# A change to a kernel

A Trainium2 kernel in Tile. Each change is traced through the code before it is run; then its result is given, and at the end why.

## The inputs

From the reference program:

~~~python
D_MODEL = 2048
BATCH = 1
SEQ = 256
DEPTH = 2
N_META = 16
N_MIXERS = 2
N_RWKV = (DEPTH + 1) // 2
N_GLA = DEPTH // 2
D_FF = 4 * D_MODEL
NORM_EPS = 1e-6
RW_HEAD = 64
RW_HEADS = D_MODEL // RW_HEAD
RW_DECAY_LORA = 96
RW_AAA_LORA = 96
RW_MV_LORA = 64
RW_GATE_LORA = 256
RW_GN_EPS = 64e-5
GLA_HEADS = 4
GLA_DK = D_MODEL // 2
GLA_DV = D_MODEL
GLA_HK = GLA_DK // GLA_HEADS
GLA_HV = GLA_DV // GLA_HEADS
GLA_GATE_LORA = 16
GLA_TAU = 16.0
GLA_CHUNK = 64
GLA_HEAD_EPS = 1e-5
GLA_IN = 2 * GLA_DK + 2 * GLA_DV + GLA_GATE_LORA
kernel_name = 'meta_rwkv7_gla_sqrelu_hybrid'
_drawn_inputs = setup_inputs
def setup_inputs(seed: int = 0) -> dict:
    key = jax.random.key(seed)
    ks = iter(jax.random.split(key, 48))
    f32 = jnp.float32
    D = D_MODEL
    def nrm(shape, scale):
        return jax.random.normal(next(ks), shape, f32) * scale
    def unif(shape, lo, hi):
        return jax.random.uniform(next(ks), shape, f32, lo, hi)
    return {
        'x': nrm((BATCH, SEQ, D), 1.0),
        'meta': nrm((N_META, D), 1.0),
        'norm_mix': 1.0 + nrm((DEPTH, D), 0.05),
        'norm_mlp': 1.0 + nrm((DEPTH, D), 0.05),
        'norm_f': 1.0 + nrm((D,), 0.05),
        'mlp_w1': nrm((DEPTH, D, D_FF), D ** -0.5),
        'mlp_w2': nrm((DEPTH, D_FF, D), D_FF ** -0.5),
        'rw_mix': unif((N_RWKV, 6, D), 0.0, 1.0),
        'rw_w_rkv': nrm((N_RWKV, 3, D, D), D ** -0.5),
        'rw_w0': unif((N_RWKV, D), -6.0, -0.5),
        'rw_w1': nrm((N_RWKV, D, RW_DECAY_LORA), D ** -0.5),
        'rw_w2': nrm((N_RWKV, RW_DECAY_LORA, D), 0.5 * RW_DECAY_LORA ** -0.5),
        'rw_a0': nrm((N_RWKV, D), 0.1),
        'rw_a1': nrm((N_RWKV, D, RW_AAA_LORA), D ** -0.5),
        'rw_a2': nrm((N_RWKV, RW_AAA_LORA, D), RW_AAA_LORA ** -0.5),
        'rw_v0': nrm((N_RWKV - 1, D), 0.1),
        'rw_v1': nrm((N_RWKV - 1, D, RW_MV_LORA), D ** -0.5),
        'rw_v2': nrm((N_RWKV - 1, RW_MV_LORA, D), RW_MV_LORA ** -0.5),
        'rw_g1': nrm((N_RWKV, D, RW_GATE_LORA), D ** -0.5),
        'rw_g2': nrm((N_RWKV, RW_GATE_LORA, D), RW_GATE_LORA ** -0.5),
        'rw_k_k': 0.85 + nrm((N_RWKV, D), 0.05),
        'rw_k_a': 1.0 + nrm((N_RWKV, D), 0.05),
        'rw_r_k': nrm((N_RWKV, RW_HEADS, RW_HEAD), 0.1),
        'rw_ln_w': 1.0 + nrm((N_RWKV, D), 0.05),
        'rw_ln_b': nrm((N_RWKV, D), 0.01),
        'rw_w_o': nrm((N_RWKV, D, D), D ** -0.5),
        'gla_w_in': nrm((N_GLA, D, GLA_IN), D ** -0.5),
        'gla_w_a2': nrm((N_GLA, GLA_GATE_LORA, GLA_DK), GLA_GATE_LORA ** -0.5),
        'gla_b_a': nrm((N_GLA, GLA_DK), 0.1),
        'gla_gn_w': 1.0 + nrm((N_GLA, GLA_DV), 0.05),
        'gla_w_o': nrm((N_GLA, GLA_DV, D), GLA_DV ** -0.5),
    }
def setup_inputs(seed=0):
    import zlib
    import numpy as np
    out = dict(_drawn_inputs(seed))
    spreads = {}
    factors = {'rw_w1': 3.741, 'rw_w2': 3.787, 'rw_ln_b': 8.0, 'gla_b_a': 3.003, 'gla_gn_w': 3.212}
    for name, (base, spread) in spreads.items():
        noise = np.random.default_rng([zlib.crc32(name.encode()), seed]).standard_normal(out[name].shape)
        drawn = base * np.exp(spread * noise) if base else spread * noise
        out[name] = __import__('jax').numpy.asarray(drawn.astype(out[name].dtype))
    for name, factor in factors.items():
        out[name] = (out[name] * factor).astype(out[name].dtype)
    return out
~~~

## The kernel

This version passes the check below. Parts that the changes do not touch are left out, as marked.

~~~python
from contextlib import ExitStack
import numpy as np
import concourse.bass as bass
import concourse.tile as tile
from concourse import mybir
from concourse._compat import with_exitstack
F32 = mybir.dt.float32
F32R = mybir.dt.float32r
AF = mybir.ActivationFunctionType
ALU = mybir.AluOpType
AX = mybir.AxisListType
PSUM = bass.MemoryType.PSUM
DRAM = bass.MemoryType.DRAM
P = 128
D = 2048
KT = D // P
NMETA = 16
SEQ = 256
T = NMETA + SEQ
TQ = 320
FF = 4 * D
NHB = FF // D
HEAD = 64
NG = 4
C = 64
NC4 = 4
DECAY = float(np.exp(-0.5))
NORM_EPS = 1e-6
GN_EPS = 64e-5
HK = 256
HV = 512
GH = 4
TAU = 16.0
HEAD_EPS = 1e-5
VEC = ["norm_mix0", "norm_mix1", "norm_mlp0", "norm_mlp1", "norm_f", "mix0", "mix1", "mix2", "mix3",
       "mix4", "mix5", "w0", "a0", "k_k", "k_a", "r_k", "ln_w", "ln_b", "gn_w"]
VI = {n: i for i, n in enumerate(VEC)}
class Kern:
    def __init__(self, ctx, tc, ap):
        self.ctx, self.tc, self.nc, self.ap = ctx, tc, tc.nc, ap
        self.cp = ctx.enter_context(tc.tile_pool(name="cp", bufs=1))
        self.wp = ctx.enter_context(tc.tile_pool(name="wp", bufs=1))
        self.ps = ctx.enter_context(tc.tile_pool(name="ps", bufs=1, space=PSUM))
        self.dp = ctx.enter_context(tc.tile_pool(name="dp", bufs=1, space=DRAM))
        self.uid = 0
        self.hp = ctx.enter_context(tc.tile_pool(name="hp", bufs=1))
        self.xp = ctx.enter_context(tc.tile_pool(name="xp", bufs=1))
        self.hres = self.t(self.hp, [P, KT, T], "hres")
        self.raw_bufs, self.hi_bufs = 3, 2
        self.split_parts = 1
    def nm(self, s):
        self.uid += 1
        return f"{s}_{self.uid}"
    def t(self, pool, shape, tag, bufs=1, dt=F32):
        return pool.tile(shape, dt, tag=tag, bufs=bufs, name=self.nm(tag))
    def xs(self, pool):
        if pool is not self.xp:
            return [self.t(pool, [P, 2, T], "x", KT, F32R) for _ in range(KT)]
        pairs = [self.t(pool, [P, 4, T], "x", KT // 2, F32R) for _ in range(KT // 2)]
        return [p[:, 2 * i : 2 * i + 2] for p in pairs for i in range(2)]
    def pt(self, tag, bufs):
        return self.ps.tile([P, 512], F32, tag=tag, bufs=bufs, name=self.nm(tag))
    def pj(self):
        return self.pt("pj", 2)
    def pm(self):
        return self.pt("pm", 1)
    def ptr(self):
        return self.pt("pt", 2)
    def pry(self):
        return self.pt("pry", 1)
    def pu(self):
        return self.pt("pu", 2)
    def vec(self, name, j):
        c = VI[name] * KT + j
        return self.vecs[:, c : c + 1]
    def consts(self):
# ... lines 77 to 80 left out
        self.bones = self.cst[:, 128:256]
# ... lines 82 to 96 left out
        for e in (NORM_EPS, GN_EPS, HEAD_EPS):
            x = self.t(self.cp, [P, 1], f"eps{len(self.eps)}")
            nc.vector.memset(x, e)
            self.eps[e] = x
    def wload(self, src, prio=2000):
        nc = self.nc
        with self.tc.high_priority(offset=prio) if prio else ExitStack():
# ... lines 104 to 113 left out
        return hi, lo
    def mm3(self, out, hi, lo, ws, xh, xl, first, last):
        nc = self.nc
        nc.tensor.matmul(out, hi[:, ws], xh, start=first, stop=False)
        nc.tensor.matmul(out, hi[:, ws], xl, start=False, stop=False)
        nc.tensor.matmul(out, lo[:, ws], xh, start=False, stop=last)
    def proj(self, srcs, x, n, off=0, bank=None):
        ps = bank() if bank else self.pj()
        nk = 8 * len(srcs)
        for i, s in enumerate(srcs):
            hi, lo = self.wload(s)
            for j in range(8):
                kt = 8 * i + j
                xt = x[kt]
                self.mm3(ps[:, :n], hi, lo, slice(j * P, (j + 1) * P), xt[:, 0, off : off + n],
                         xt[:, 1, off : off + n], kt == 0, kt == nk - 1)
        return ps[:, :n]
# ... lines 131 to 143 left out
    def joined(self, pool, halves):
        nc = self.nc
        a, b = halves
        c = self.t(pool, [P, SEQ], "cj", 2)
        nc.scalar.copy(c, b)
        nc.vector.tensor_tensor(out=c, in0=a, in1=c, op=ALU.add)
        return c
    def addto(self, h, halves):
        for a in halves:
            self.nc.vector.tensor_tensor(out=h, in0=a, in1=h, op=ALU.add)
    def proj32(self, srcs, x, n):
        nc = self.nc
        ps = self.pj()
        for i, s in enumerate(srcs):
            with self.tc.high_priority(offset=2000):
                raw = self.t(self.wp, [P, 1024], "raw", self.raw_bufs)
                nc.sync.dma_start(raw, s)
            for j in range(8):
                kt = 8 * i + j
                nc.tensor.matmul(ps[:, :n], raw[:, j * P : (j + 1) * P], x(kt), start=kt == 0, stop=kt == 8 * len(srcs) - 1)
        return ps[:, :n]
    def rstd_from(self, pool, ss, n, scale, eps, tag, bufs=1):
        nc = self.nc
        r = self.t(pool, [P, n], tag, bufs)
        nc.scalar.activation(r, ss, AF.Ln, scale=scale, bias=self.eps[eps])
        nc.scalar.activation(r, r, AF.Exp, scale=-0.5)
        return r
    def prep(self, tmp, kt, h, gname, xt, acc, n):
        nc = self.nc
        g = self.vec(gname, kt)
        nc.scalar.mul(xt[:, 0, :n], h, g)
        nc.vector.scalar_tensor_tensor(out=xt[:, 1, :n], in0=h, scalar=g, in1=xt[:, 0, :n].bitcast(F32),
                                       op0=ALU.mult, op1=ALU.subtract)
        self.sqacc(tmp, kt, h, acc, n)
    def sqacc(self, tmp, kt, h, acc, n, bufs=1):
        nc = self.nc
        if kt == 0:
            nc.scalar.activation(acc[:, :n], h, AF.Square)
        else:
            sq = self.t(tmp, [P, T], "sq", bufs)
            nc.scalar.activation(sq[:, :n], h, AF.Square)
            nc.vector.tensor_tensor(out=acc[:, :n], in0=acc[:, :n], in1=sq[:, :n], op=ALU.add)
    def accstd(self, pool, acc, n, tag="acc", bufs=1):
        ss = self.pm()
        self.nc.tensor.matmul(ss[:, :n], self.ones, acc[:, :n], start=True, stop=True)
        return self.rstd_from(pool, ss[:, :n], n, 1.0 / D, NORM_EPS, tag, bufs)
    def mlp(self, layer, x, rstd, hres, off, done):
# ... lines 191 to 193 left out
        with ExitStack() as es:
            hp = es.enter_context(tc.tile_pool(name=f"hid{layer}", bufs=1, side="right", reuse_waits="tile"))
# ... lines 196 to 209 left out
            def down(b, hid):
                for f in range(KT):
                    src = [w2[f, 2 * b + i] for i in range(2)]
                    self.addto(hres[:, f, off:], self.projw(src, hid) if n == SEQ else [self.proj(src, hid, n)])
                    if b == NHB - 1:
                        done(f)
# ... lines 216 to 221 left out
    def rwkv(self, done):
        nc, tc, ap = self.nc, self.tc, self.ap
        tt = lambda o, a, b, op=ALU.mult: nc.vector.tensor_tensor(out=o, in0=a, in1=b, op=op)
        hres = self.hres
        outer = ExitStack()
        rp = outer.enter_context(tc.tile_pool(name="rw", bufs=1, reuse_waits="tile"))
# ... lines 228 to 230 left out
        rr = [self.t(rp, [P, T], f"r{i}") for i in range(KT)]
        WC = self.t(rp, [P, KT, NC4], "WC")
        early = ExitStack()
        ep = early.enter_context(tc.tile_pool(name="early", bufs=1, side="right", reuse_waits="tile"))
        early2 = ExitStack()
        e2 = early2.enter_context(tc.tile_pool(name="early2", bufs=1, side="right", reuse_waits="tile"))
# ... lines 237 to 256 left out
        def mixed(o, kt, i):
            nc.vector.scalar_tensor_tensor(out=o, in0=d[:, kt], scalar=self.vec(f"mix{i}", kt), in1=hnp[:, kt, 1:],
                                           op0=ALU.mult, op1=ALU.add)
        def hl(mt, xm):
            nc.scalar.copy(mt[:, 0], xm)
            tt(mt[:, 1], xm, mt[:, 0].bitcast(F32), ALU.subtract)
        def mix1(i, mt, kt):
            xm = self.t(e2, [P, T], "xm", 2)
            mixed(xm, kt, i)
            hl(mt, xm)
        def mix(i, pool):
            out = [self.t(pool, [P, 2, T], "x", KT, F32R) for _ in range(KT)]
            for kt in range(KT):
                mix1(i, out[kt], kt)
            return out
        def mix32(i, pool):
            x = [self.t(pool, [P, 2, T], "x", KT) for _ in range(KT // 2)]
            for kt in range(KT):
                mixed(x[kt // 2][:, kt % 2], kt, i)
            return lambda kt: x[kt // 2][:, kt % 2]
# ... lines 277 to 279 left out
        NR = KT // 2
# ... lines 281 to 286 left out
        for kt in range(KT):
# ... lines 288 to 293 left out
            hl(xr[kt], xm)
            hi, lo = self.wload(ap["w_r0"][kt], 0)
            for f in range(NR):
                self.mm3(pss[f], hi, lo, slice(f * P, f * P + P), xr[kt][:, 0], xr[kt][:, 1], kt == 0, kt == KT - 1)
        for kt in range(KT):
            tt(d[:, kt], hnp[:, kt, :T], hnp[:, kt, 1:], ALU.subtract)
        for f in range(NR):
            nc.scalar.copy(rr[f], pss[f])
        xw = mix32(1, ep)
        xa = mix32(4, ep)
        tc.keep_in_program_order(nc.scalar.preload_act_table_set("sigmoid_and_others"))
        for f in (NR, NR + 1):
            nc.scalar.copy(rr[f], self.proj(pair(wr, f), xr, T))
        tw = self.t(e2, [P, T], "tw")
        nc.scalar.activation(tw, self.proj32(pair(lw, 0), xw, T), AF.Tanh)
        ta = self.t(e2, [P, T], "ta")
        nc.scalar.copy(ta, self.proj32(pair(lw, 1), xa, T))
        def lora(f):
            l2 = self.t(e2, [96, 2, P], "l2", 2)
            nc.sync.dma_start(l2, ap["lora2"][f])
            st = self.t(ep, [P, 2, T], "ca", 2)
            zw, za = self.pm(), self.pry()
            nc.tensor.matmul(zw[:, :T], l2[:, 0], tw[:96], start=True, stop=True)
            nc.tensor.matmul(za[:, :T], l2[:, 1], ta[:96], start=True, stop=True)
            sg = self.t(ep, [P, T], "iW", 2)
            nc.scalar.activation(sg, zw[:, :T], AF.Sigmoid, bias=self.vec("w0", f))
            nc.scalar.activation(st[:, 1], za[:, :T], AF.Sigmoid, bias=self.vec("a0", f))
            nc.vector.tensor_tensor_scan(out=st[:, 0], data0=m64, data1=sg, initial=0.0, op0=ALU.mult, op1=ALU.add)
            nc.sync.dma_start(cad[f], st.rearrange("p a t -> p (a t)"))
        xg = mix32(5, ep)
        for f in range(NR + 2, KT):
            nc.scalar.copy(rr[f], self.proj(pair(wr, f), xr, T))
            if f == NR + 2:
                for i in range(2):
# ... lines 328 to 331 left out
        tc.keep_in_program_order(nc.scalar.preload_act_table_set("natural_log_exp_and_others"))
        five = lambda x: x[:, :TQ].rearrange("p (c t) -> p c t", c=5)
        bks, ars = ([self.t(ep, [P, 5, 2, C], n, 2) for _ in range(2)] for n in ("bk", "ar"))
        kks, iWs = ([self.t(ep, [P, TQ], n, 2) for _ in range(2)] for n in ("kk", "iW"))
# ... lines 336 to 340 left out
                nc.gpsimd.memset(x[:, T:], 0.0)
            nc.gpsimd.memset(kxs[i][:, :, T:], 0.0)
            nc.gpsimd.memset(Wfs[i][:, T + 1 :], 0.0)
            nc.gpsimd.memset(Wfs[i][:, 0:1], 1.0)
        left = ExitStack()
        slot = lambda tag, n: self.t(self.wp if tag in ("hi", "lo", "raw") else self.xp if tag == "x" else lp, [P, n], tag,
                                     dict(ring=2, hi=2, lo=2, raw=self.raw_bufs, x=KT // 2)[tag])
        order = [(c, g) for g in range(4) for c in range(2)] + [(c, g) for c in (2, 3) for g in range(4)]
        order += [(4, g) for g in range(4)]
        loaded = []
        def uload(c, g):
            t = slot("ring", 1024).rearrange("p (a f n) -> p a f n", a=2, f=4)
            for i, d in enumerate((bkd, ard)):
                nc.sync.dma_start(t[:, i], d[c][:, 4 * g : 4 * g + 4])
            return t
        def more():
            if order:
                loaded.append((uload(*order[0]), *order.pop(0)))
        for f in range(KT):
            r = rr[f]
            bk, ar, kk, iW, kx, Wf = (b[f % 2] for b in (bks, ars, kks, iWs, kxs, Wfs))
            W = Wf[:, 1:]
            ps = self.proj(pair(wk, f), xk, T, bank=self.ptr if f % 2 else None)
            ca = self.t(ep, [P, 2, T], "ca", 2)
            nc.sync.dma_start(ca.rearrange("p a t -> p (a t)"), cad[f])
            sq = self.t(ep, [P, T], "sq", 2)
            nc.scalar.activation(W[:, :T], ca[:, 0], AF.Exp, scale=-DECAY)
            nc.scalar.activation(iW[:, :T], ca[:, 0], AF.Exp, scale=DECAY)
            nc.scalar.mul(kk[:, :T], ps, self.vec("k_k", f))
            nc.scalar.activation(sq, kk[:, :T], AF.Square)
            kn = kx[:, 0, :T]
            nc.scalar.activation(kn, ca[:, 1], AF.Identity, scale=self.vec("k_a", f), bias=self.omka[:, f : f + 1])
            ss = self.pm()[:, :T]
            nc.tensor.matmul(ss, self.bones, sq, start=True, stop=True)
            nc.scalar.activation(sq, ss, AF.Ln, bias=self.tiny)
            nc.scalar.activation(sq, sq, AF.Exp, scale=-0.5)
            tt(kn, ps, kn)
            nc.vector.scalar_tensor_tensor(out=kk[:, :T], in0=sq, scalar=1e12, in1=kk[:, :T], op0=ALU.min, op1=ALU.mult)
            tt(ar[:, :, 0], five(kk), five(Wf))
            nc.scalar.copy(ar[:, :, 0, 0], kk[:, ::C])
            tt(kx[:, 1, :T], kk[:, :T], ca[:, 1])
            tt(bk.rearrange("p c s t -> p s c t"), kx.rearrange("p s (c t) -> p s c t", c=5),
# ... lines 383 to 387 left out
            nc.vector.scalar_tensor_tensor(out=r, in0=r, scalar=self.vec("r_k", f), in1=kn, op0=ALU.mult, op1=ALU.mult)
            nc.scalar.copy(WC[:, f], W[:, C - 1 : 4 * C : C])
            if f == 3:
                xv = self.xs(self.xp)
                for kt in range(KT):
                    mix1(3, xv[kt], kt)
                early2.close()
                lp = left.enter_context(tc.tile_pool(name="rec0", bufs=1, reuse_waits="tile"))
                AMs = [self.t(lp, [P, 32, P], f"AM{c}") for c in range(2)]
                more()
                more()
        early.close()
        rec = ExitStack()
        kp = rec.enter_context(tc.tile_pool(name="rec", bufs=1, side="right", reuse_waits="tile"))
        AMs += [self.t(kp, [P, 32, P], f"AM{c}") for c in range(2, NC4)]
        AMr = self.t(kp, [64, 32, 64], "AMr")
        TA, X, T2 = (self.t(kp, [P, 32, 32], n) for n in ("TA", "X", "T2"))
        X4 = self.t(kp, [64, 16, 32], "X4")
        sb = self.t(kp, [P, KT, HEAD], "S")
        amof = lambda c: AMs[c] if c < NC4 else AMr
        def scores(t, c, g, bank):
            n = C if c < NC4 else 32
            pv = [bank().rearrange("p (h m) -> p h m", h=4)[: 2 * n, :, : 2 * n] for _ in range(2)]
            for p in range(4):
                for q in range(2):
                    rows = slice(64 * q, 64 * q + 64)
                    ar = t[rows, 1, p].rearrange("p (s t) -> p s t", s=2)[:, :, :n]
                    for u in range(2):
                        nc.tensor.matmul(pv[q][n * u : n * u + n, p], t[rows, 0, p, C * u : C * u + n], ar,
                                         start=True, stop=True)
            pe(0.95)
            return lambda: mask(c, g, pv, n)
        def mask(c, g, pv, n):
            mk = self.maskA if c < NC4 else self.maskR
            for q in range(2):
                dve(0.73 if c < NC4 else 0.44)
                tt(amof(c)[:, 8 * g + q : 8 * g + 8 : 2], pv[q], mk.unsqueeze(1).to_broadcast([2 * n, 4, 2 * n]))
        upd = lambda n: self.t(kp, [P, 256], "upd", 1)[:, :n]
        cost = lambda n: 0.19 + 0.00103 * n
        clock = [0.0, 0.0]
        todo, slack = [], [0.6]
        def pe(us):
            clock[0] += us
            fill()
        def dve(us):
            clock[1] = max(clock) + us
        def fill(all=False):
            while todo:
                if todo[0][1] is None:
                    todo[0][1] = next(todo[0][0], "end")
                c = todo[0][1]
                if c == "end":
                    todo.pop(0)
                    continue
                if not all and clock[1] + c > clock[0] + slack[0]:
                    return
                clock[1] = max(clock[1], clock[0] - 2.0) + c
                todo[0][1] = None
        def eliminate(X, n, rows):
            k = rows.stop - rows.start
            x = X[rows]
            for s in range(1, n - 1):
                a, m = n - 1 - s, s
                yield cost(a * m)
                w = upd(a * m)[rows].rearrange("p (a b) -> p a b", a=a)
                tt(w, x[:, s + 1 : n, s : s + 1].to_broadcast([k, a, m]), x[:, s : s + 1, :m].to_broadcast([k, a, m]))
                yield cost(a * m)
                tt(x[:, s + 1 : n, :m], x[:, s + 1 : n, :m], w, ALU.add)
        def invert(i):
            bands = [(2 * i + a, b) for a in range(2) for b in range(2)]
            diag = lambda c, u: AMs[c][64 + 32 * u : 96 + 32 * u, :, 32 * u : 32 * u + 32]
            halves = (slice(0, 16), slice(16, 32))
            for b, (c, u) in enumerate(bands):
                nc.scalar.copy(TA[32 * b : 32 * b + 32], diag(c, u))
            for k in halves:
                yield 1.15
                nc.vector.transpose(X[:, k], TA.rearrange("p h t -> p t h")[:, k])
            nc.gpsimd.memset(X.rearrange("p a b -> p (a b)")[:, ::33], 1.0)
            yield from eliminate(X, 32, slice(0, P))
            for k in halves:
                yield 1.15
                nc.vector.transpose(T2.rearrange("p h s -> p s h")[:, k], X.rearrange("p t s -> p s t")[:, k])
            for k in halves:
                yield 1.15
                nc.vector.transpose(TA.rearrange("p h t -> p t h")[:, k], X[:, k])
            for b, (c, u) in enumerate(bands):
                nc.scalar.copy(diag(c, u), TA[32 * b : 32 * b + 32])
            nc.scalar.copy(X[64:96], T2[0:32])
        def invert_short():
            a = AMr[32:64, :, 0:16].rearrange("p h t -> p t h")
            yield 1.15
            nc.vector.transpose(X4[32:64], a)
            nc.gpsimd.memset(X4[32:64].rearrange("p a b -> p (a b)")[:, ::33], 1.0)
            yield from eliminate(X4, 16, slice(32, 64))
            yield 1.15
            nc.vector.transpose(a, X4[32:64])
        def merge1(i, banks):
            for a in range(2):
                am, t11, qs, pq = AMs[2 * i + a], (X, T2)[a], (TA, X)[a], banks[a]()
                for h in range(32):
                    o, k = 32 * (h % 4), 32 * (h // 4)
                    nc.tensor.matmul(pq[o : o + 32, k : k + 32], am[64:96, h, 32:64], t11[64:96, h], start=True, stop=True)
                for j in range(4):
                    nc.scalar.copy(qs[96:128, j::4], pq[32 * j : 32 * j + 32, :256].rearrange("p (h t) -> p h t", h=8))
        def merge2(i, banks):
            for a in range(2):
                am, qs, pq = AMs[2 * i + a], (TA, X)[a], banks[a]()
                for h in range(32):
                    o, k = 32 * (h % 4), 32 * (h // 4)
                    nc.tensor.matmul(pq[o : o + 32, k : k + 32], qs[96:128, h], am[96:128, h, 32:64], start=True, stop=True)
                for j in range(4):
                    nc.scalar.copy(am[64:96, j::4, 32:64], pq[32 * j : 32 * j + 32, :256].rearrange("p (h t) -> p h t", h=8))
        half = lambda x: x.rearrange("p (h v) -> p h v", h=8)
        uvs, ras, bkts, rys, BKz, ARz, pSs = {}, {}, {}, {}, {}, {}, {}
        def geom(c):
            full = c < NC4
            n = C if full else 32
            lo, up = slice(0, n), slice(n, 2 * n)
            return full, n, C if full else T - NC4 * C, amof(c), lo, up, (up, lo)
        def bload(z, c):
            BKz[z] = slot("ring", 1024).rearrange("p (f n) -> p f n", f=8)
            nc.sync.dma_start(BKz[z], bkd[c][:, 8 * z : 8 * z + 8])
        def aload(z, c):
            ARz[z, c] = slot("x", 1024).rearrange("p (f n) -> p f n", f=8)
            nc.sync.dma_start(ARz[z, c], ard[c][:, 8 * z : 8 * z + 8])
        def centre(z, c, tags):
            full, n, nr = geom(c)[:3]
            w = 2 * C if full else nr
            uv = [slot(tag, 1024).rearrange("p (h v) -> p h v", h=16) for tag in tags]
            for i, x in enumerate(uv):
                uvs[z, c + i] = x
            if not full:
                nc.gpsimd.memset(uv[0][: 2 * n], 0.0)
            pvs = [self.ptr() for _ in range(2)]
            for j, pv in enumerate(pvs):
                for p in range(4):
                    nc.tensor.matmul(pv[:w, p * P : p * P + P], hres[:, 8 * z + 4 * j + p, c * C : c * C + w], self.cent,
                                     start=True, stop=True)
            pe(1.95)
            for i, x in enumerate(uv):
                for j, pv in enumerate(pvs):
                    nc.scalar.copy(x[:nr, 8 * j : 8 * j + 8], half(pv[i * C : i * C + nr]))
        def keys(z, c):
            bkts[z] = slot("lo", 1024).rearrange("p (f n) -> p f n", f=8)
            for j in range(2):
                pb = self.ptr()
                for p in range(4):
                    nc.tensor.transpose(pb[:, p * P : p * P + P], BKz[z][:, 4 * j + p], self.ident)
                nc.scalar.copy(bkts[z][:, 4 * j : 4 * j + 4], pb.rearrange("p (f n) -> p f n", f=4))
            pe(1.05)
        def sides(z, c):
            full, n, nr, am, lo, up, at = geom(c)
            ra, uv = ras[z, c], uvs[z, c]
            nc.scalar.mul(uv[up, 0::2], ra[at[0]], -1.0)
            dve(0.65)
            nc.vector.tensor_scalar(out=uv[up, 1::2], in0=ra[at[1]], scalar1=-1.0, scalar2=None, op0=ALU.mult)
        def inner1(z, c, i):
            full, n, nr, am, lo, up, at = geom(c)
            nc.tensor.matmul(ras[z, c][at[i % 2], i // 2], am[:n, 16 * z + i, :n], uvs[z, c][:n, i], start=i < 2,
                             stop=c == 0 and i > 13)
        def inner(z, c):
            ras[z, c] = half(self.pj())
            for i in range(16):
                inner1(z, c, i)
            pe(1.0)
        def state(z, c):
            full, n, nr, am, lo, up, at = geom(c)
            AR, ra = ARz[z, c], ras[z, c]
            ry = rys[z, c] = half((self.pry if z else self.pm)())
            def a_part(p, q):
                rows = slice(64 * q, 64 * q + 64)
                nc.tensor.matmul(ra[at[q], p], AR[rows, p, :n], sb[rows, 8 * z + p], start=False, stop=p == 7)
            def r_part(p, q):
                rows = slice(64 * q, 64 * q + 64)
                nc.tensor.matmul(ry[rows, p, :nr], sb[rows, 8 * z + p], AR[rows, p, C : C + nr], start=p == 0, stop=False)
            if full:
                for p in range(8):
                    for q, part in ((0, a_part), (1, r_part), (1, a_part), (0, r_part)):
                        part(p, q)
            else:
                for part in (a_part, r_part):
                    for p in range(8):
                        for q in range(2):
                            part(p, q)
            pe(1.1)
            sides(z, c)
        def solve(z, c):
            full, n, nr, am, lo, up, at = geom(c)
            uv, pu = uvs[z, c], half(self.pu())
            nu = n if full else 16
            both = c < 3
            if c < NC4:
                ras[z, c + 1] = half(self.pj())
            for p in range(8):
                for i in (2 * p, 2 * p + 1):
                    o = n * (1 - i % 2)
                    nc.tensor.matmul(pu[o : o + nu, p], am[up, 16 * z + i, :nu], uv[up, i], start=True, stop=True)
                for i in (2 * p, 2 * p + 1) if both else ():
                    inner1(z, c + 1, i)
            pe(1.1)
            nc.scalar.copy(uv[n : n + nu, 0::2], pu[n : n + nu])
            dve(0.65)
            nc.vector.tensor_copy(uv[n : n + nu, 1::2], pu[0:nu])
            if c == 3:
                for i in range(16):
                    inner1(z, 4, i)
                pe(1.0)
        def learn(z, c):
            uv, pS = uvs[z, c], half(self.pu())
            for i in range(16):
                k = slice(64 * (i % 2), 64 * (i % 2) + 64)
                nc.tensor.matmul(pS[k, i // 2], bkts[z][:, i // 2, k], uv[:, i], start=i < 2, stop=i > 13)
            s, w = sb[:, 8 * z : 8 * z + 8], WC[:, 8 * z : 8 * z + 8, c].unsqueeze(2).to_broadcast([P, 8, HEAD])
            pe(1.05)
            if c:
                dve(0.69)
                tt(s, pS, s, ALU.add)
            dve(0.69)
            tt(s, s if c else pS, w)
        def emit(z, c):
            full, n, nr, am, lo, up, at = geom(c)
            uv, ry = uvs[z, c], rys[z, c] if c else half((self.pry if z else self.pm)())
            for i in range(16):
                k = slice(64 * (i % 2), 64 * (i % 2) + 64)
                nc.tensor.matmul(ry[k, i // 2, :nr], uv[: 2 * n, i], am[: 2 * n, 16 * z + i, n : n + nr],
                                 start=c == 0 and i < 2, stop=i > 13)
            pe(1.05)
            nc.scalar.copy(hres[:, 8 * z : 8 * z + 8, c * C : c * C + nr], ry[:, :, :nr])
        gw = lambda f: AMs[0 if f < 15 else 1].rearrange("p a b -> p (a b)")[:, f % 15 * T : f % 15 * T + T]
        g2s = {}
        def gate(f):
            if f % 4 == 0:
                g2s[f // 4] = slot("raw", 1024).rearrange("p (f i n) -> p f i n", f=4, i=2)
                nc.sync.dma_start(g2s[f // 4], ap["g2"][f : f + 4].rearrange("f p i n -> p f i n"))
            pg = self.ptr()[:, :T]
            for i in range(2):
                nc.tensor.matmul(pg, g2s[f // 4][:, f % 4, i], gs[i], start=i == 0, stop=i == 1)
            pe(1.0)
            nc.scalar.copy(gw(f), pg)
        def bonus(f):
            dve(0.5)
            nc.vector.scalar_tensor_tensor(out=rr[f], in0=rr[f], scalar=self.vec("ln_b", f), in1=gw(f), op0=ALU.add,
                                           op1=ALU.mult)
        yo = []
        ys = {}
        def variance(f):
            sq = ys[f] = self.t(kp, [P, T], "ysq", 5)
            nc.scalar.activation(sq, hres[:, f], AF.Square)
            va = self.pm()[:, :T]
            nc.tensor.matmul(va, self.bones, sq, start=True, stop=True)
            nc.scalar.activation(sq, va, AF.Ln, scale=1.0 / HEAD, bias=self.eps[GN_EPS])
            nc.scalar.activation(sq, sq, AF.Exp, scale=-0.5)
        def scaled(f):
            sq = ys[f]
            nc.vector.scalar_tensor_tensor(out=sq, in0=hres[:, f], scalar=self.vec("ln_w", f), in1=sq, op0=ALU.mult,
                                           op1=ALU.mult)
            nc.sync.dma_start(hres[:, f], ap["hT"][:, f])
            tt(sq, sq, gw(f))
            tt(sq, sq, rr[f], ALU.add)
            nc.scalar.copy(yo[f][:, 0], sq)
        def low(f):
            tt(yo[f][:, 1], ys[f], yo[f][:, 0].bitcast(F32), ALU.subtract)
        srcs = [s for f in range(KT) for s in pair(wv, f)] + [ap["rw_oK"][k] for k in range(KT)]
        weights = []
        def ahead():
            if srcs:
                weights.append(self.wload(srcs.pop(0)))
        def v_proj(f):
            ps = self.pj()[:, :T]
            for i in range(2):
                hi, lo = weights.pop(0)
                for j in range(8):
                    if j == 2 and (f, i) != (KT - 1, 1):
                        ahead()
                    kt = 8 * i + j
                    self.mm3(ps, hi, lo, slice(j * P, j * P + P), xv[kt][:, 0], xv[kt][:, 1], kt == 0, kt == KT - 1)
                    yield
            nc.scalar.copy(hres[:, f], ps)
        def unit():
            m = scores(*loaded.pop(0), self.pu if len(order) % 2 else self.ptr)
            more()
            return m
        self.split_parts = 2
        ahead()
        with tc.manual_schedule(engines={mybir.EngineType.PE, mybir.EngineType.DVE}):
            later, step, mstep = [], 0, None
            at = [16 * f + s for f in range(KT) for s in ((4, 9, 14) if f < 2 else (4, 12) if f in (2, 12, 13) else (12,) if 3 < f < 12 else ())]
            for f in range(KT):
                for _ in v_proj(f):
                    step += 1
                    pe(0.376)
                    if step % 8 == 3 and step < 16 * KT - 4:
                        dve(1.34)
                    for x in [x for x in later if x[0] <= step]:
                        later.remove(x)
                        x[1]()
                    if step in at:
                        later.append((step + 4, unit()))
                        if step == 44:
                            later.append((49, lambda: todo.append([invert(0), None])))
                    if step % 16 == (14 if f < 2 else 12):
                        rk = (self.pry if f % 2 else self.pm)()[:, :T]
                        nc.tensor.matmul(rk, self.bones, rr[f], start=True, stop=True)
                        pe(0.66)
                        later.append((16 * f + 21, lambda f=f, rk=rk: (dve(0.44), tt(rr[f], rk, hres[:, f]))))
                    if step > 50 and not todo and mstep is None:
                        mstep = step + 18
                    if step == mstep:
                        merge1(0, (self.ptr, self.ptr))
                        pe(1.4)
                    if mstep and step == mstep + 4:
                        merge2(0, (self.ptr, self.ptr))
                        pe(1.4)
                    if mstep and step == max(mstep + 6, 194):
                        todo.append([invert(1), None])
                    if step == 249:
                        bload(0, 0)
                        centre(0, 0, ("x", "x"))
                    if step == 252:
                        keys(0, 0)
            for x in later:
                x[1]()
            if mstep is None or mstep + 6 >= 16 * KT:
                raise RuntimeError(f"{mstep}")
            slack[0] = 0.25
            inner(0, 0)
            sides(0, 0)
            bload(1, 0)
            centre(1, 0, ("x", "x"))
            aload(0, 1)
            aload(1, 1)
            for c in range(5):
                if c:
                    state(0, c)
                    learn(1, c - 1)
                    emit(1, c - 1)
                    if c < 3:
                        aload(1, c + 1)
                if c < 3:
                    bload(0, c + 1)
                solve(0, c)
                if c:
                    state(1, c)
                else:
                    inner(1, 0)
                    sides(1, 0)
                if c < NC4:
                    keys(1, c)
                    learn(0, c)
                emit(0, c)
                solve(1, c)
                if c < 3:
                    bload(1, c + 1)
                    keys(0, c + 1)
                    if c:
                        aload(0, c + 1)
                if c == 0:
                    for z in range(2):
                        centre(z, 2, ("x", "hi"))
                if c == 1:
                    for f in range(8):
                        gate(f)
                    fill(True)
                    merge1(1, (self.ptr, self.ptr))
                    pe(1.4)
                    gate(8)
                    gate(9)
                    merge2(1, (self.ptr, self.ptr))
                    pe(1.4)
                    todo.append([invert_short(), None])
                if c == 2:
                    for z in range(2):
                        centre(z, 4, ("x",))
                    for f in range(10):
                        bonus(f)
                if c == 3:
                    fill(True)
                    aload(0, 4)
                    aload(1, 4)
            ahead()
            yo += self.xs(self.xp)
            gate(10)
            emit(1, 4)
            variance(0)
            gate(11)
            variance(1)
            gate(12)
            scaled(0)
            variance(2)
            gate(13)
            low(0)
            gate(14)
            gate(15)
            ahead()
            scaled(1)
            NB = 7
            pss = [b()[:, :T] for b in (self.pj, self.pj, self.ptr, self.ptr, self.pu, self.pu, self.pry)]
            for kt in range(KT):
                if kt + 2 < KT:
                    if kt + 2 > 9:
                        bonus(kt + 2)
                    scaled(kt + 2)
                if kt + 1 < KT:
                    low(kt + 1)
                hi, lo = weights.pop(0)
                for f in range(NB):
                    if f == 3 and kt + 3 < KT:
                        variance(kt + 3)
                    self.mm3(pss[f], hi, lo, slice(f * P, f * P + P), yo[kt][:, 0], yo[kt][:, 1], kt == 0, kt == KT - 1)
                if kt < KT - 2:
                    ahead()
# ... lines 799 to 801 left out
        for f in range(KT):
            ps = pss[f] if f < NB else self.proj(pair(ap["rw_o"], f), yo, T)
            tt(hres[:, f], ps, hres[:, f], ALU.add)
            done(f)
        outer.close()
    def gla(self, x, rstd, hres, done):
        nc, tc, ap = self.nc, self.tc, self.ap
        tt = lambda o, a, b, op=ALU.mult: nc.vector.tensor_tensor(out=o, in0=a, in1=b, op=op)
        es = ExitStack()
        gp = es.enter_context(tc.tile_pool(name="gla", bufs=1, side="right", reuse_waits="tile"))
        win = ap["gla_in"]
        pair = lambda f: [win[f, 0], win[f, 1]]
        gc = self.t(gp, [P, 832], "gc")
        nc.sync.dma_start(gc, ap["gcst"])
# ... lines 816 to 828 left out
        KX = [self.t(gp, [P, 2, ext[i]], f"KX{i}") for i in range(4)]
        for i in range(4):
            nc.gpsimd.memset(KX[i][:, :, NMETA + C * (i + 1) :], 0.0)
        VV = [[self.t(gp, [P, 3, HV], f"V{n}{i}", 1, F32R) for n in "hl"] for i in range(2)]
# ... lines 833 to 835 left out
        A = self.t(gp, [P, 3, 2, SEQ], "A", 1, F32R)
        nc.gpsimd.memset(A[:, 2].bitcast(F32), 0.0)
        def hl(h, l, src):
            nc.scalar.copy(h, src)
            tt(l, src, h.bitcast(F32), ALU.subtract)
        for hd in range(GH):
            Q = self.t(gp, [P, 2, SEQ], "Q", 2)
# ... lines 843 to 883 left out
            VH, VL = VV[hd % 2]
# ... lines 885 to 951 left out
def trunk(ctx, tc, ap):
    K = Kern(ctx, tc, ap)
    nc = tc.nc
    out, hres = ap["out"], K.hres
    st = {}
    def operand(gname, off, pool):
        def f(kt):
            if kt == 0:
                p = pool()
                st["x"] = K.xs(p)
                st["acc"] = K.t(K.sp, [P, T], "acc")
            K.prep(K.sp, kt, hres[:, kt, off:], gname, st["x"][kt], st["acc"], T - off)
        return f
    def x2():
        K.x2p = K.sp = ctx.enter_context(tc.tile_pool(name="x2", bufs=1, side="right", reuse_waits="tile"))
        return K.x2p
# ... lines 968 to 973 left out
    def last(kt):
        if kt == 0:
            st["acc"] = K.t(K.sp, [P, T], "acc")
        h = hres[:, kt, NMETA:]
        K.sqacc(K.sp, kt, h, st["acc"], SEQ)
        nc.scalar.mul(h, h, K.vec("norm_f", kt))
# ... lines 980 to 985 left out
def _tiles(w):
    k, f = w.shape
    return np.ascontiguousarray(w.reshape(k // 1024, 8, P, f // P, P).transpose(3, 0, 2, 1, 4)).reshape(
        f // P, k // 1024, P, 1024)
def _pad(w, cols):
    out = np.zeros((w.shape[0], cols), w.dtype)
    out[:, : w.shape[1]] = w
    return out
def _cols(v):
    return v.reshape(-1, P).T
# ... lines 996 to 1014 left out
def kernel(**inputs):
# ... lines 1016 to 1050 left out
    ap = {k: nc.dram_tensor(k + "_d", v.shape, _mybir.dt.from_np(v.dtype), kind="ExternalInput").ap()
          for k, v in arr.items()}
    ap["out"] = nc.dram_tensor("out_d", (P, KT, n), F32, kind="ExternalOutput").ap()
# ... lines 1054 to 1059 left out
~~~

## The check

Each version is built for the chip and then run in the instruction-level simulator with its race detector on. The run must end, and the outputs must be finite and agree with the reference within bounds. A version can fail by a data race, a semaphore race, a deadlock, NaN or inf, wrong values, a read of memory that it has not written, or a refusal by the build. The simulator fills memory that was never written with NaN and refuses most reads of bytes that still belong to an earlier tile. Tile gives a tile its slot at its first write; tiles of one tag take their slots in the order in which the code first writes them, while other ready work may be reordered; a deadlock over slots is found when the kernel is built. The race detector takes semaphore waits and drains, with what follows from them, as order. Queue order serves between TensorE's matmuls and transposes, except in the row-tile case below; on another engine it does not order a compute instruction's write after an earlier compute instruction's read, whatever the distance. It also counts as data races, when nothing orders them, two engines on one PSUM bank and 32-partition quadrant, reads included; two matmuls from different row tiles of one tiling mode into one bank and quadrant; and two Pool instructions in which different Q7 cores both read or both write the same 16 partitions, the cores being counted from each operand's start partition. A wait on an engine's compute instruction covers its earlier compute instructions. Most reads of SBUF or PSUM bytes last written under another tensor's name are refused, padding included.

## Change 1, to the kernel above

~~~diff
--- before.py
+++ after.py
@@ -344,7 +344,7 @@
             nc.gpsimd.memset(Wfs[i][:, 0:1], 1.0)
         left = ExitStack()
         slot = lambda tag, n: self.t(self.wp if tag in ("hi", "lo", "raw") else self.xp if tag == "x" else lp, [P, n], tag,
-                                     dict(ring=2, hi=2, lo=2, raw=self.raw_bufs, x=KT // 2)[tag])
+                                     dict(ring=3, hi=2, lo=2, raw=self.raw_bufs, x=KT // 2)[tag])
         order = [(c, g) for g in range(4) for c in range(2)] + [(c, g) for c in (2, 3) for g in range(4)]
         order += [(4, g) for g in range(4)]
         loaded = []
@@ -356,6 +356,10 @@
         def more():
             if order:
                 loaded.append((uload(*order[0]), *order.pop(0)))
+        def bsum(f):
+            rk = self.pu()[:, :T]
+            nc.tensor.matmul(rk, self.bones, rr[f], start=True, stop=True)
+            nc.scalar.copy(rr[f], rk)
         for f in range(KT):
             r = rr[f]
             bk, ar, kk, iW, kx, Wf = (b[f % 2] for b in (bks, ars, kks, iWs, kxs, Wfs))
@@ -370,6 +374,8 @@
             nc.scalar.activation(sq, kk[:, :T], AF.Square)
             kn = kx[:, 0, :T]
             nc.scalar.activation(kn, ca[:, 1], AF.Identity, scale=self.vec("k_a", f), bias=self.omka[:, f : f + 1])
+            if f:
+                bsum(f - 1)
             ss = self.pm()[:, :T]
             nc.tensor.matmul(ss, self.bones, sq, start=True, stop=True)
             nc.scalar.activation(sq, ss, AF.Ln, bias=self.tiny)
@@ -393,16 +399,18 @@
                     mix1(3, xv[kt], kt)
                 early2.close()
                 lp = left.enter_context(tc.tile_pool(name="rec0", bufs=1, reuse_waits="tile"))
-                AMs = [self.t(lp, [P, 32, P], f"AM{c}") for c in range(2)]
-                more()
-                more()
+                AMs = [self.t(lp, [P, 32, P], "AM0")]
+                for _ in range(3):
+                    more()
+        bsum(KT - 1)
         early.close()
         rec = ExitStack()
         kp = rec.enter_context(tc.tile_pool(name="rec", bufs=1, side="right", reuse_waits="tile"))
-        AMs += [self.t(kp, [P, 32, P], f"AM{c}") for c in range(2, NC4)]
+        AM2, AM1, AM3 = (self.t(kp, [P, 32, P], f"AM{c}") for c in (2, 1, 3))
+        AMs += [AM1, AM2, AM3]
         AMr = self.t(kp, [64, 32, 64], "AMr")
         TA, X, T2 = (self.t(kp, [P, 32, 32], n) for n in ("TA", "X", "T2"))
-        X4 = self.t(kp, [64, 16, 32], "X4")
+        X4 = T2.rearrange("p a b -> p (a b)")[0:64, :512].rearrange("p (a b) -> p a b", a=16)
         sb = self.t(kp, [P, KT, HEAD], "S")
         amof = lambda c: AMs[c] if c < NC4 else AMr
         def scores(t, c, g, bank):
@@ -425,7 +433,7 @@
         upd = lambda n: self.t(kp, [P, 256], "upd", 1)[:, :n]
         cost = lambda n: 0.19 + 0.00103 * n
         clock = [0.0, 0.0]
-        todo, slack = [], [0.6]
+        todo, slack = [], [1.0]
         def pe(us):
             clock[0] += us
             fill()
@@ -470,9 +478,11 @@
             for k in halves:
                 yield 1.15
                 nc.vector.transpose(TA.rearrange("p h t -> p t h")[:, k], X[:, k])
+            yield 1.3
             for b, (c, u) in enumerate(bands):
-                nc.scalar.copy(diag(c, u), TA[32 * b : 32 * b + 32])
-            nc.scalar.copy(X[64:96], T2[0:32])
+                (nc.scalar.copy if b < 2 else nc.vector.tensor_copy)(diag(c, u), TA[32 * b : 32 * b + 32])
+            yield 0.65
+            nc.vector.tensor_copy(X[64:96], T2[0:32])
         def invert_short():
             a = AMr[32:64, :, 0:16].rearrange("p h t -> p t h")
             yield 1.15
@@ -481,22 +491,21 @@
             yield from eliminate(X4, 16, slice(32, 64))
             yield 1.15
             nc.vector.transpose(a, X4[32:64])
-        def merge1(i, banks):
-            for a in range(2):
-                am, t11, qs, pq = AMs[2 * i + a], (X, T2)[a], (TA, X)[a], banks[a]()
-                for h in range(32):
-                    o, k = 32 * (h % 4), 32 * (h // 4)
-                    nc.tensor.matmul(pq[o : o + 32, k : k + 32], am[64:96, h, 32:64], t11[64:96, h], start=True, stop=True)
-                for j in range(4):
-                    nc.scalar.copy(qs[96:128, j::4], pq[32 * j : 32 * j + 32, :256].rearrange("p (h t) -> p h t", h=8))
-        def merge2(i, banks):
-            for a in range(2):
-                am, qs, pq = AMs[2 * i + a], (TA, X)[a], banks[a]()
-                for h in range(32):
-                    o, k = 32 * (h % 4), 32 * (h // 4)
-                    nc.tensor.matmul(pq[o : o + 32, k : k + 32], qs[96:128, h], am[96:128, h, 32:64], start=True, stop=True)
-                for j in range(4):
-                    nc.scalar.copy(am[64:96, j::4, 32:64], pq[32 * j : 32 * j + 32, :256].rearrange("p (h t) -> p h t", h=8))
+        def merge(c, bank, second, ve=False):
+            am, t11, qs, pq = AMs[c], (X, T2)[c % 2], (TA, X)[c % 2], bank()
+            for h in range(32):
+                o, k = 32 * (h % 4), 32 * (h // 4)
+                nc.tensor.matmul(pq[o : o + 32, k : k + 32], qs[96:128, h] if second else am[64:96, h, 32:64],
+                                 am[96:128, h, 32:64] if second else t11[64:96, h], start=True, stop=True)
+            pe(0.8)
+            for j in range(4):
+                dst = am[64:96, j::4, 32:64] if second else qs[96:128, j::4]
+                src = pq[32 * j : 32 * j + 32, :256].rearrange("p (h t) -> p h t", h=8)
+                if ve and j % 2:
+                    dve(0.42)
+                    nc.vector.tensor_copy(dst, src)
+                else:
+                    nc.scalar.copy(dst, src)
         half = lambda x: x.rearrange("p (h v) -> p h v", h=8)
         uvs, ras, bkts, rys, BKz, ARz, pSs = {}, {}, {}, {}, {}, {}, {}
         def geom(c):
@@ -615,7 +624,7 @@
             nc.scalar.copy(hres[:, 8 * z : 8 * z + 8, c * C : c * C + nr], ry[:, :, :nr])
         gw = lambda f: AMs[0 if f < 15 else 1].rearrange("p a b -> p (a b)")[:, f % 15 * T : f % 15 * T + T]
         g2s = {}
-        def gate(f):
+        def gate(f, ve=False):
             if f % 4 == 0:
                 g2s[f // 4] = slot("raw", 1024).rearrange("p (f i n) -> p f i n", f=4, i=2)
                 nc.sync.dma_start(g2s[f // 4], ap["g2"][f : f + 4].rearrange("f p i n -> p f i n"))
@@ -623,15 +632,22 @@
             for i in range(2):
                 nc.tensor.matmul(pg, g2s[f // 4][:, f % 4, i], gs[i], start=i == 0, stop=i == 1)
             pe(1.0)
-            nc.scalar.copy(gw(f), pg)
+            if ve:
+                dve(0.44)
+                nc.vector.tensor_copy(gw(f), pg)
+            else:
+                nc.scalar.copy(gw(f), pg)
         def bonus(f):
-            dve(0.5)
             nc.vector.scalar_tensor_tensor(out=rr[f], in0=rr[f], scalar=self.vec("ln_b", f), in1=gw(f), op0=ALU.add,
                                            op1=ALU.mult)
+        def bonuses():
+            for f in range(10):
+                yield 0.52
+                bonus(f)
         yo = []
         ys = {}
         def variance(f):
-            sq = ys[f] = self.t(kp, [P, T], "ysq", 5)
+            sq = ys[f] = (TA, X)[f % 6 // 3].rearrange("p a b -> p (a b)")[:, f % 3 * T : f % 3 * T + T]
             nc.scalar.activation(sq, hres[:, f], AF.Square)
             va = self.pm()[:, :T]
             nc.tensor.matmul(va, self.bones, sq, start=True, stop=True)
@@ -657,7 +673,7 @@
             for i in range(2):
                 hi, lo = weights.pop(0)
                 for j in range(8):
-                    if j == 2 and (f, i) != (KT - 1, 1):
+                    if j == 1 and (f, i) != (KT - 1, 1):
                         ahead()
                     kt = 8 * i + j
                     self.mm3(ps, hi, lo, slice(j * P, j * P + P), xv[kt][:, 0], xv[kt][:, 1], kt == 0, kt == KT - 1)
@@ -671,12 +687,12 @@
         ahead()
         with tc.manual_schedule(engines={mybir.EngineType.PE, mybir.EngineType.DVE}):
             later, step, mstep = [], 0, None
-            at = [16 * f + s for f in range(KT) for s in ((4, 9, 14) if f < 2 else (4, 12) if f in (2, 12, 13) else (12,) if 3 < f < 12 else ())]
+            at = [16 * f + s for f in range(KT) for s in ((4, 9, 14) if f < 2 else (4, 12) if f == 2 or 8 < f < 15 else ())]
             for f in range(KT):
                 for _ in v_proj(f):
                     step += 1
                     pe(0.376)
-                    if step % 8 == 3 and step < 16 * KT - 4:
+                    if step % 8 == 2 and step < 16 * KT - 4:
                         dve(1.34)
                     for x in [x for x in later if x[0] <= step]:
                         later.remove(x)
@@ -685,20 +701,14 @@
                         later.append((step + 4, unit()))
                         if step == 44:
                             later.append((49, lambda: todo.append([invert(0), None])))
-                    if step % 16 == (14 if f < 2 else 12):
-                        rk = (self.pry if f % 2 else self.pm)()[:, :T]
-                        nc.tensor.matmul(rk, self.bones, rr[f], start=True, stop=True)
-                        pe(0.66)
-                        later.append((16 * f + 21, lambda f=f, rk=rk: (dve(0.44), tt(rr[f], rk, hres[:, f]))))
+                    if step % 16 == 12:
+                        later.append((16 * f + 21, lambda f=f: (dve(0.44), tt(rr[f], rr[f], hres[:, f]))))
                     if step > 50 and not todo and mstep is None:
-                        mstep = step + 18
-                    if step == mstep:
-                        merge1(0, (self.ptr, self.ptr))
-                        pe(1.4)
-                    if mstep and step == mstep + 4:
-                        merge2(0, (self.ptr, self.ptr))
-                        pe(1.4)
-                    if mstep and step == max(mstep + 6, 194):
+                        mstep = step + 8
+                    if mstep and step - mstep in (0, 1, 5, 6):
+                        k = step - mstep
+                        merge(k % 5, self.pry if k % 5 else self.pm, k > 4)
+                    if mstep and step == max(mstep + 8, 245):
                         todo.append([invert(1), None])
                     if step == 249:
                         bload(0, 0)
@@ -721,6 +731,12 @@
                     state(0, c)
                     learn(1, c - 1)
                     emit(1, c - 1)
+                    if c == 1:
+                        centre(1, 2, ("x", "hi"))
+                    if c == 2:
+                        merge(3, self.ptr, False)
+                    if c == 3:
+                        centre(1, 4, ("x",))
                     if c < 3:
                         aload(1, c + 1)
                 if c < 3:
@@ -742,24 +758,22 @@
                     if c:
                         aload(0, c + 1)
                 if c == 0:
-                    for z in range(2):
-                        centre(z, 2, ("x", "hi"))
+                    centre(0, 2, ("x", "hi"))
                 if c == 1:
-                    for f in range(8):
+                    for f in range(5):
                         gate(f)
+                    for f in range(5, 8):
+                        gate(f, True)
                     fill(True)
-                    merge1(1, (self.ptr, self.ptr))
-                    pe(1.4)
-                    gate(8)
+                    merge(2, self.ptr, False, True)
+                    gate(8, True)
                     gate(9)
-                    merge2(1, (self.ptr, self.ptr))
-                    pe(1.4)
+                    merge(2, self.ptr, True, True)
                     todo.append([invert_short(), None])
+                    todo.append([bonuses(), None])
                 if c == 2:
-                    for z in range(2):
-                        centre(z, 4, ("x",))
-                    for f in range(10):
-                        bonus(f)
+                    merge(3, self.ptr, True)
+                    centre(0, 4, ("x",))
                 if c == 3:
                     fill(True)
                     aload(0, 4)
~~~

### Trace

1. Hunks in order.
   - `ring=3`: tag "ring" of `lp`, 4 KiB per slot.
   - `bsum(f)`: one `pu` bank, a matmul with `bones`, ACT writes `rr[f]` in place; called at `f - 1` in the loop and for KT-1 after it.
   - `f == 3` block: only AM0 stays in `lp`, and three `more()` calls replace two.
   - AM1 moves to `kp`; `X4` becomes a view of `T2`.
   - `slack` 1.0; `invert` ends with some DVE copies and new yields.
   - `merge` replaces `merge1`/`merge2`, with the bank as an argument.
   - `gate` may copy on DVE; `bonuses` becomes a generator; `ysq` moves into `TA`/`X`.
   - `ahead()` moves to j == 1; the `at` list, `mstep` and the bonus-sum timing change.
   - `centre(1, 2, ...)`, `centre(1, 4, ...)` and the merges of chunk 3 move within the c loop.

2. `ring=3`, space. `lp` held two AM tiles (32 KiB) and 8 KiB of ring; now 16 + 12. `kp` gains 16384 and loses 2048 (X4) and 5 x 1088 (ysq). The net is 4096 - 2048 - 5440, a shrinkage, so no sum is needed.

3. `bsum`. Does anything between need the old `rr[f-1]`? The last printed write is `nc.vector.scalar_tensor_tensor(out=r, in0=r, scalar=self.vec("r_k", f), in1=kn, ...)` at the end of trip f-1. `bsum(f-1)` in trip f reads that and writes the head sums back; the consumer is now `tt(rr[f], rr[f], hres[:, f])`. Same value as the old `rk` times `hres`. The matmul precedes the ACT copy by data dependence, and both are Tile-tracked. It closes.

4. Third `more()`. Which data does it load? `order = [(c, g) for g in range(4) for c in range(2)] + ...` starts (0,0), (1,0), (0,1), (1,1). `more` calls `uload(*order[0])`, which issues `nc.sync.dma_start(t[:, i], d[c][:, 4 * g : 4 * g + 4])` for `bkd` and `ard`.
   - First call: c=0, g=0, indices 0:4.
   - Second: c=1, g=0, indices 0:4.
   - Third, new: c=0, g=1, indices 4:8.

5. Who has written indices 4:8 by then? The calls sit inside `if f == 3:` of `for f in range(KT)`. The index is the feature tile: `bload` reads `bkd[c][:, 8 * z : 8 * z + 8]` and `scores` puts group g into heads `8 * g + q : 8 * g + 8`, that is four tiles of two heads. The values for tile f come from `ps = self.proj(pair(wk, f), xk, T, ...)` and `bk`, `ar` of trip f, two rotating buffers `b[f % 2]`. The stores stand in left-out lines 383 to 387, but whatever their form, values of f = 4..7 do not exist in program order at trip 3.

6. Could scheduling put the load after the stores? Tile derives dependences from the order in which the code emits accesses. The load of 4:8 in trip 3 comes before the stores of trips 4 to 7, so those become writes after a read and wait for the load. No later call reloads (0,1): `order.pop(0)` removes it, and the third `unit()` at step 14 consumes this slot. With two calls, (0,1) was loaded by `more()` inside the first `unit()`, after the whole loop. So `bkd[0]` and `ard[0]` are read at 4:8 before anything wrote there: a read of never-written DRAM.

7. Remaining places: unit counts. `at` gives 3+3+2 for f < 3 and 2 each for f = 9..14, in all 20, matching 8 + 8 + 4 in `order`. The c = 0,1 units end at step 44 with their mask at 48, before `invert(0)` at 49. The c = 2,3 units end at 204, mask 208, before `invert(1)`. Banks alternate from `len(order)` = 17 (pu), and the last three use `ptr` at 220, 228, 236 with masks four steps later. No slot cycle appears.

8. Does `RuntimeError` fire? Invert costs 2(30 x 0.19 + 0.00103 x 4960) + 6.9 + 1.95 = 30.47. Running the clocks: at step 50 they read 26.4 and 28.45. At step 238 the PE clock permits about 30.6 after the DVE loads, so the generator ends near 238 and `mstep` is about 246. `mstep + 6` = 252 is below 256, and `invert(1)` is queued at about 254. Tight, but it does not raise by this count.

9. `merge`. For k = 0, 1, 5, 6, `k % 5` gives c = 0, 1, 0, 1 and `k > 4` marks the second pass; banks are pm, pry, pm, pry, each drained by ACT before its next use. `ve` sends quadrants 1 and 3 to DVE and 0 and 2 to ACT, so the two engines stay in different bank quadrants, which the Trainium skill's PSUM page allows. For c = 3 the first pass reads `T2[64:96]` and writes `X[96:128]`. `invert_short` writes `T2[32:64]` through `X4`, disjoint rows under the same tensor.

10. Centres and gates. `solve(1, 1)` needs `uvs[1, 2]`, made by `centre(1, 2, ...)` early in c = 1; `solve(1, 3)` needs `uvs[1, 4]`, made early in c = 3. The x-tag order stays centre(0,2), centre(1,2), aload(1,2), aload(0,2). `gw(0..9)` are written before `bonuses` is queued, and `fill(True)` at c = 3 drains it. `ysq` uses 3 x 272 = 816 of 1024 words in `TA` and `X`, after both are finished with. These close. `wload` is partly left out; nothing above rests on it.

11. Weighing: the load of step 6 happens on every schedule, in the trunk's first layer, well before the new merges or gates run. If the simulator let the read through, NaN would reach the chunk-0 scores; the unwritten read comes first. The forecast is a read of never-written memory, with NaN as the lesser alternative.

Verdict before the run: it reads memory that it has not written, or goes out of bounds (chance of passing: 5 in 100).

### Result

The version produced NaN or inf.

~~~text
NonfiniteError: bkd_5_79 has 65536 nan elements, 100%
~~~

## Trying a fix

Steps 5 and 6 found this. The 65536 elements are P x 4 x 128, one `bkd` load of group (0, 1), all NaN. The third `more()` must follow trip 7's stores, so it moves to the end of that trip, as the first two follow trip 3.

~~~diff
--- before.py
+++ after.py
@@ -401,6 +401,8 @@
                 lp = left.enter_context(tc.tile_pool(name="rec0", bufs=1, reuse_waits="tile"))
                 AMs = [self.t(lp, [P, 32, P], "AM0")]
-                for _ in range(3):
-                    more()
+                more()
+                more()
+            if f == 7:
+                more()
         bsum(KT - 1)
         early.close()
~~~

Tiles 4 to 7 exist by the end of trip 7, so the load of 4:8 finds written data and Tile makes it wait. Three loads are still ahead before the first `unit()`, and `order` still holds 17 entries, so banks and clocks stay as they were. By the counted clocks `mstep` is 246 and `invert(1)` is queued at 254. The risk left is a fault in the merges or moved centres that the NaN hid; the code shows none. Chance of passing: 84 in 100.

The patched version passed the check.

The run confirms that the load after trip 7 finds written data, and it raised no `RuntimeError`; it shows neither `mstep` = 246 nor 254. The patched version was not run on a chip. That trip 7's stores precede the new call rests on left-out lines, by likeness to `f == 3`. The patch cures the fault and keeps three loads ahead; the third call comes four trips later. The other hunks passed together, none tested alone.

## Why change 1 failed

Tile takes dependences from the order in which the code writes the accesses. A store written after a load becomes a write after that read, so no schedule can put it first and supply the data. The rule comes from Tile's access tracking; the check adds that memory never written holds NaN.

Before the change, the two calls at `f == 3` took only g = 0, and the first `unit()`, after the whole loop, loaded `(0, 1)`. A chip would load whatever bytes the HBM held there into the scores, so it is harmed too.

The trace in hindsight. The place was right, but the form of the failure was not. Steps 4 to 6 decided it: the popped pairs, tiles 4:8, and values that come only in trips 4 to 7.

Step 11 is false in "the unwritten read comes first", with NaN as "the lesser alternative": the result is a `NonfiniteError` on the source of the load itself.

Recounted and sound: 30.47 in step 8, 26.4 and 28.45 at step 50, 20 units in step 7, 816 words in step 10. The patched version passed with the merges, the moved centres and `X4` as a view of `T2` in place, which speaks for the simulator only.

Step 5 touched left-out lines 383 to 387 but did not rest on them.

To carry over. When a prefetch inside a producing loop is deepened, list which indices each extra call pops and check that the loop trips producing them have already been emitted; in Tile a load written before its stores is ordered before them, not after.
